# A change to a kernel

A Trainium2 kernel in raw Bass. Each change is traced through the code before it is run; then its result is given, and at the end why.

## The inputs

From the reference program:

~~~python
D_MODEL = 1024
BATCH = 1
SEQ = 1024
DEPTH = 1
ATTN_HEADS = 4
ATTN_QK_DIM = 64
ATTN_V_DIM = 2 * ATTN_QK_DIM
ATTN_WIDTH = ATTN_HEADS * ATTN_V_DIM
QK_COLS = ATTN_HEADS * ATTN_QK_DIM
Q_BLOCK = 128
CONV_WIDTH = D_MODEL // 4
CONV_KERNEL = 31
SSM_WIDTH = D_MODEL // 4
SSM_GROUP = 16
SSM_GROUPS = SSM_WIDTH // SSM_GROUP
SSM_STATE = 64
MIX_WIDTH = ATTN_WIDTH + CONV_WIDTH + SSM_WIDTH
IN_COLS = 4 * QK_COLS + ATTN_WIDTH + 2 * CONV_WIDTH + SSM_WIDTH
REL_BUCKETS = 32
REL_MAX_EXACT = REL_BUCKETS // 2
REL_MAX_DIST = 128
N_EXPERT_GROUPS = 4
EXPERTS_PER_GROUP = 8
N_EXPERTS = N_EXPERT_GROUPS * EXPERTS_PER_GROUP
TOP_K_IN_GROUP = 2
EXPERT_FF = D_MODEL // 2
MOE_BLOCK = 256
RMS_EPS = 1e-6
LN_EPS = 1e-5
kernel_name = "hymba_diffattn_conformer_s5_hmoe"
~~~

The reference program's inputs, by name, type and shape:

~~~text
x: float32 [1, 1024, 1024]
rel_bias: float32 [32, 4]
ln1_g: float32 [1, 1024]
w_in: float32 [1, 1024, 2304]
lam_q1: float32 [1, 64]
lam_k1: float32 [1, 64]
lam_q2: float32 [1, 64]
lam_k2: float32 [1, 64]
subln_g: float32 [1, 128]
conv_w: float32 [1, 31, 256]
conv_b: float32 [1, 256]
conv_ln_g: float32 [1, 256]
conv_ln_b: float32 [1, 256]
ssm_lam_re: float32 [1, 16, 64]
ssm_lam_im: float32 [1, 16, 64]
ssm_log_dt: float32 [1, 16]
ssm_b_re: float32 [1, 16, 64, 16]
ssm_b_im: float32 [1, 16, 64, 16]
ssm_c_re: float32 [1, 16, 16, 64]
ssm_c_im: float32 [1, 16, 16, 64]
ssm_d: float32 [1, 256]
ssm_glu_w: float32 [1, 256, 256]
ssm_glu_b: float32 [1, 256]
w_out: float32 [1, 1024, 1024]
ln2_g: float32 [1, 1024]
group_router_w: float32 [1, 1024, 4]
group_router_b: float32 [1, 4]
expert_router_w: float32 [1, 1024, 32]
expert_router_b: float32 [1, 32]
w_gate: float32 [1, 32, 1024, 512]
w_up: float32 [1, 32, 1024, 512]
w_down: float32 [1, 32, 512, 1024]
final_g: float32 [1024]
~~~

## The kernel

This version passes the check below. Parts that the changes do not touch are left out, as marked.

~~~python
import math
from contextlib import ExitStack
import numpy as np
import concourse.bass as bass
import concourse.mybir as mybir
from concourse.mybir import ActivationFunctionType as ACT
from concourse.mybir import AluOpType as ALU
from concourse.mybir import AxisListType as AX
F32 = mybir.dt.float32
BF16 = mybir.dt.bfloat16
I32 = mybir.dt.int32
U32 = mybir.dt.uint32
P = 128
D = 1024
L = 1024
KD = D // P
NT = L // P
PROWS = 25 + 62
HEADS, DK, DV = 4, 64, 128
CH = 256
# ... lines 21 to 24 left out
NC = L // CHUNK
# ... lines 26 to 28 left out
EXPERTS, EGROUPS, EPG, FF = 32, 4, 8, 512
FK = FF // P
HALF = P // 2
MAXBLK = EXPERTS + 2 * L // HALF
EXTRA = MAXBLK - EXPERTS
AHEAD = 4
NBLK = MAXBLK + AHEAD
SLOTS = 3
SLOT = 3 * KD * FF
# ... lines 38 to 42 left out
ROUND = 12582912.0
PI = 3.1415925
CHUNKS = [(1024, "v"), (2048, "ssm"), (1280, "v"), (1792, "gate"), (1536, "a"),
# ... lines 46 to 53 left out
    return out
UNITS = units()
LAST_UNIT = {c: max(n for n, u in enumerate(UNITS) if u[0] == c) for c in range(len(CHUNKS))}
EARLY_UNITS = len(UNITS) - 2
MISC = ([("conv_to_tok", i) for i in range(4)] + [("ssm_to_ch", i) for i in range(4)]
# ... lines 59 to 65 stand in the diff
    return sum(parts(j) for j in range(k))
def tile_at(k, off):
    t, r = divmod(k - off, HEADS)
    return t if r == 0 and 0 <= t < NT else None
def unit_bank(u):
# ... lines 71 to 73 left out
def build(nc, t):
    with ExitStack() as ctx:
        def sb(name, shape, dt=F32):
            return ctx.enter_context(nc.sbuf_tensor(name, shape, dt))
        def sem(name):
            return ctx.enter_context(nc.semaphore(name))
        x2_dram = nc.dram_tensor("x2_rows", [L, D], F32, kind="Internal").ap()
        band_rows = nc.dram_tensor("band_rows", [HEADS, P, 384], F32, kind="Internal").ap()
        toep_rows = nc.dram_tensor("toep_rows", [GROUPS, GCH, 2 * P], F32, kind="Internal").ap()
        h2_dram = nc.dram_tensor("h2_rows", [L, D], F32, kind="Internal").ap()
        h2_half = h2_dram.rearrange("n (h d) -> (n h) d", h=2)
        x2_half = x2_dram.rearrange("n (h d) -> (n h) d", h=2)
        RD = sb("RD", [P, 8192])
        band = sb("band", [P, HEADS, 256])
        xr = sb("xr", [P, 1024])
        W = sb("W", [P, 40960])
# ... lines 90 to 94 left out
        RG = W[:, 32768:40960]
# ... lines 96 to 99 left out
        mixT = RD[:, :].rearrange("p (k n) -> p k n", k=KD)
# ... lines 101 to 103 left out
        x2 = RG[:, 2048:5120].rearrange("p (t n) -> p t n", t=3)
# ... lines 105 to 108 left out
        convo = RD[:, 4096:6144].rearrange("p (c n) -> p c n", c=2)
# ... lines 110 to 116 left out
        st = [RG[:, 6144:7168], RG[:, 7168:8192], RD[:, 6144:7168], RD[:, 7168:8192]]
# ... lines 118 to 121 left out
        CAR = RD[:, 0:1152].rearrange("p (a t h) -> p a t h", a=PAIRS, t=9)
        CAI = RD[:, 1152:2304].rearrange("p (a t h) -> p a t h", a=PAIRS, t=9)
        VBR = RD[:, 6144:7168].rearrange("p (a i h) -> p a i h", a=PAIRS, i=CHUNK)
        VBI = RD[:, 7168:8192].rearrange("p (a i h) -> p a i h", a=PAIRS, i=CHUNK)
        s0 = 2304
        def scratch(n):
# ... lines 128 to 130 left out
            return RD[:, s0 - n:s0]
# ... lines 132 to 152 left out
        xg = [RD[:, 512 * q:512 * q + 512] for q in range(AHEAD)]
        xgT = RD[:, 2048:2560]
        actT = RD[:, 2560:2816]
        actb = RD[:, 2816:3072]
        yb = [RD[:, 3072:3584], RD[:, 3584:4096]]
        ylast = RD[:, 4096:4608]
        ends = RD[:, 5376:5376 + EXPERTS].bitcast(I32)
        counts_i = RD[:, 5664:5671].bitcast(I32)
        cur = RD[:, 5680:5681].bitcast(U32)
        pdump = RD[:, 5690:5690 + 3 + AHEAD]
        stab = RD[:, 5408:5408 + (1 + SLOTS) * MAXBLK].bitcast(I32).rearrange("p (n b) -> p n b", n=1 + SLOTS)
        down1 = RD[:, 6144:8192].rearrange("p (k n) -> p k n", k=FK)
        upgate1 = W[:, 3 * SLOT:3 * SLOT + KD * FF].rearrange("p (k g n) -> p k g n", k=KD, g=2)
        x3 = W[:, 2 * SLOT:2 * SLOT + NT * D].rearrange("p (t n) -> p t n", t=NT)
        def slot_up(s):
            return W[:, s * SLOT:s * SLOT + KD * FF].rearrange("p (h k n) -> p h k n", h=2, k=KD // 2)
        def slot_gate(s):
            return W[:, s * SLOT + KD * FF:s * SLOT + 2 * KD * FF].rearrange("p (h k n) -> p h k n", h=2, k=KD // 2)
        def slot_down(s):
            return W[:, s * SLOT + 2 * KD * FF:(s + 1) * SLOT].rearrange("p (h k n) -> p h k n", h=2, k=FK // 2)
        r0 = 0
        def route(n):
# ... lines 175 to 177 left out
            return RD[:, r0 - n:r0]
        slot1h = route(2048).rearrange("p (r n) -> p r n", r=16)
        blk1h = route(16 * NBLK).rearrange("p (r n) -> p r n", r=16)
        bval = route(32 * NBLK).rearrange("p (r n v) -> p r n v", r=16, v=2)
        before0 = r0
# ... lines 183 to 191 left out
            RR[_name] = rr[:, _o:_o + _n]
            _o += _n
        assert _o <= 704
        def rrv(name, n=None):
# ... lines 196 to 201 stand in the diff
        pv = sb("pv", [P, PROWS])
        g1, g2k = pv[:, 0:8], pv[:, 8:16]
        g2e = sb("g2e", [P, KD])
        rw = sb("rw", [P, KD, 36])
        rbias = sb("rbias", [P, 36])
# ... lines 207 to 223 left out
        rstd2 = sb("rstd2", [P, NT])
# ... lines 225 to 235 left out
        logit = gluw[:, :, :].rearrange("p k n -> p (k n)")[:, 0:NT * 36].rearrange("p (t n) -> p t n", t=NT)
        iotai = RG[:, 0:128].bitcast(I32)
        iotaf = sb("iotaf", [P, P])
        padrow = sb("padrow", [P, 1])
        toki = RG[:, 128:136].bitcast(I32)
        tokf = sb("tokf", [P, NT])
        tabi = sb("tabi", [P, NBLK], U32)
        tabg = xr[:, 0:NBLK]
        psum = ctx.enter_context(nc.psum_tensor("psum", [P, 8, 512], F32))
        def bank(i):
            return psum[:, i, :]
# ... lines 247 to 317 left out
        misc_ev = sem("misc_ev")
# ... lines 319 to 326 left out
        x2_ok = sem("x2_ok")
# ... lines 328 to 330 left out
        h2_ok = sem("h2_ok")
        h2_out = sem("h2_out")
        h2T_ps = sem("h2T_ps")
        h2T_half = sem("h2T_half")
        h2T_ok = sem("h2T_ok")
        lg_ps = sem("lg_ps")
        lg_ok = sem("lg_ok")
        gd_ok = sem("gd_ok")
        ge_ok = sem("ge_ok")
        mm_ok = sem("mm_ok")
        rank_ps = sem("rank_ps")
# ... lines 342 to 347 stand in the diff
        cur_c = sem("cur_c")
        ex_cu = sem("ex_cu")
        ex_cd = sem("ex_cd")
        ex_xT = sem("ex_xT")
# ... lines 352 to 371 left out
        g2x = g2e[:, :].rearrange("p (h c) -> p c h", h=2).unsqueeze(3)
        fgb = band[:, :, :].rearrange("p h n -> p (h n)")
        def bc(ap, shape):
            return ap.to_broadcast(shape)
# ... lines 376 to 399 left out
        set_loads = [
# ... lines 401 to 403 left out
            (rbias[:, 0:4], t["group_router_b"].to_broadcast([P, EGROUPS])),
            (rbias[:, 4:36], t["expert_router_b"].to_broadcast([P, EXPERTS])),
# ... lines 406 to 410 left out
        def _(sp):
            def load_chunk(c):
# ... lines 413 to 419 left out
                for q in range(4):
                    col = base + CH * (q % 2) + DK * (q // 2)
                    sp.dma_start(win[:, c % 3, :, DK * q:DK * q + DK], rows[:, :, col:col + DK]).then_inc(win_in[c % 3], 16)
# ... lines 423 to 429 left out
            sp.dma_start(band_rows, bc(brow[:, :].unsqueeze(1), [HEADS, P, 384])).then_inc(band_dram, 16)
# ... lines 431 to 450 left out
            def load_up(p):
                sp.dma_start(slot_up(p % SLOTS), t["w_up"][0, expert(p)].rearrange("(h p k) n -> p h k n", h=2, p=P)).then_inc(wug_in[p % SLOTS], 16)
            def load_gate(p):
                sp.dma_start(slot_gate(p % SLOTS), t["w_gate"][0, expert(p)].rearrange("(h p k) n -> p h k n", h=2, p=P)).then_inc(wug_in[p % SLOTS], 16)
            def load_down(p):
                sp.dma_start(slot_down(p % SLOTS), t["w_down"][0, expert(p)].rearrange("(h p k) n -> p h k n", h=2, p=P)).then_inc(wd_in[p % SLOTS], 16)
# ... lines 457 to 468 left out
            for i in range(NT):
                sp.wait_ge(x2_ok, 2 * i + 2)
                sp.dma_start(x2_dram[i * P:(i + 1) * P, :], x2[:, i % 3, :]).then_inc(x2_out[i % 3], 16)
                if i + 2 < NT:
                    load_x(i + 2)
                sp.wait_ge(h2_ok, i + 1)
                sp.dma_start(h2_dram[i * P:(i + 1) * P, :].rearrange("p (k n) -> p k n", k=KD),
                             mixT[:, :, i * P:(i + 1) * P]).then_inc(h2_out, 16)
# ... lines 477 to 480 left out
                    load_gate(1)
                    load_down(1)
                    sp.dma_start(fgb, t["final_g"].rearrange("(o d) -> o d", o=1).to_broadcast([P, D])).then_inc(fg_in, 16)
            load_up(2)
# ... lines 485 to 490 stand in the diff
                return sp.value_load(ends[0:1, p:p + 1], min_val=1, max_val=MAXBLK)
            gone = {}
            for p in range(SLOTS, EXPERTS + 1):
                if p < EXPERTS:
                    gone[p] = last_of(p - SLOTS)
# ... lines 496 to 498 left out
                if p > SLOTS:
# ... lines 500 to 509 left out
        def _(pool):
            n = [0]
            def link(ins):
                n[0] += 1
                ins.then_inc(pool_c, 1)
                pool.wait_ge(pool_c, n[0])
            link(pool.memset(ident[:, :], 0.0))
            pool.affine_select(out=ident[:, :], in_=ident[:, :], compare_op=ALU.not_equal, fill=1.0, base=0,
# ... lines 518 to 532 left out
            link(pool.tensor_copy(iotaf[:, :], iotai[:, :]))
            link(pool.tensor_copy(tokf[:, :], toki[:, :]))
            link(pool.tensor_scalar(padrow[:, :], tokf[:, 0:1], float(HALF), None, ALU.is_ge))
            pool.tensor_scalar(padrow[:, :], padrow[:, :], 4.0 * L, None, ALU.add).then_inc(const_ok, 1)
            pool.wait_ge(band_in, 16)
            for h in range(HEADS):
                pool.affine_select(out=band[:, h, :], in_=band[:, h, :], compare_op=ALU.is_ge, fill=NEG / SCALE,
# ... lines 540 to 542 left out
            pool.tensor_tensor(uc, uc, bc(dbc.rearrange("p (g h) -> p g h", h=GCH).unsqueeze(2), [P, GROUPS, CHUNK, GCH]), ALU.mult).then_inc(ud_ok, 1)
# ... lines 544 to 546 left out
            for k in range(SCAN_STEPS):
                d = 1 << k
                w = [P, PAIRS, NC - d]
                pr = bc(PDR[:, k, :].unsqueeze(2), w)
                pi = bc(PDI[:, k, :].unsqueeze(2), w)
# ... lines 552 to 557 left out
                pool.tensor_tensor(a[0], a[0], a[1], ALU.subtract)
# ... lines 559 to 567 left out
            def head_scale(i):
# ... lines 569 to 571 left out
                o = mixT[:, 0:HEADS, i * P:(i + 1) * P]
                pool.tensor_tensor(o, o, bc(hrstd[:, :, i].unsqueeze(2), [P, HEADS, DV]), ALU.mult).then_inc(head_o, 1)
            for k in range(ITERS):
                i = tile_at(k, 7)
                if i is not None:
                    head_scale(i)
                i = tile_at(k, 13)
                if i is not None:
                    pool.wait_ge(ms2v_ok, i + 1)
                    pool.tensor_tensor(rstd2[:, i:i + 1], ms2v[:, i:i + 1], mhalf[:, 0:1], ALU.pow).then_inc(rstd2_ok, 1)
            pool.wait_ge(tab_ps, 1)
            pool.wait_ge(h2_out, 16 * NT)
            def gather(b):
                pool.indirect_dma_start(xg[b % AHEAD], None, h2_half,
                                        bass.IndirectOffsetOnAxis(ap=tabi[:, b:b + 1], axis=0),
                                        bounds_check=2 * L - 1, oob_is_err=False).then_inc(gather_in[b % AHEAD], 16)
            def add_rows(rows, y, done):
                pool.indirect_dma_start(x2_half, bass.IndirectOffsetOnAxis(ap=rows, axis=0), y, None,
                                        bounds_check=2 * L - 1, oob_is_err=False, compute_op=ALU.add).then_inc(done, 16)
            def block_io(b):
                pool.wait_ge(ex_xT, b + 1)
                gather(b + AHEAD)
                if b:
                    pool.wait_ge(ex_ye, b)
# ... lines 596 to 604 stand in the diff
                block_io(b)
            more = pool.value_load(counts_i[0:1, 0:1], min_val=0, max_val=EXTRA)
            def extra(k):
                if k < EXTRA:
                    with pool.If(more > k):
                        block_io(EXPERTS + k)
# ... lines 611 to 613 left out
            pool.tensor_copy(cur[:, 0:1], tabi[:, bass.ds(more + (EXPERTS - 1), 1)]).then_inc(cur_c, 1)
            got = [pool.value_load(counts_i[0:1, 1 + n:2 + n], min_val=16, max_val=16 * MAXBLK) for n in range(AHEAD + 2)]
# ... lines 616 to 629 left out
        def _(act):
            n = [0]
            def link(ins):
                n[0] += 1
                ins.then_inc(act_c, 1)
                act.wait_ge(act_c, n[0])
# ... lines 636 to 647 left out
            def evac(u):
                _, kind, i = UNITS[u]
                src = bank(unit_bank(u))
# ... lines 651 to 683 left out
            for i in range(4):
                act.wait_ge(uT_ps, i + 1)
                act.activation(UT[:, 4 * i:4 * i + 4, :].rearrange("p g c -> p (g c)"), bank(i), ACT.Copy).then_inc(uT_ev, 1)
            for i in range(4):
                act.wait_ge(wi_ps, i + 1)
                dst = (WinR, WinI)[i // 2]
                act.activation(dst[:, 4 * (i % 2):4 * (i % 2) + 4, :].rearrange("p a s -> p (a s)"), bank(i), ACT.Copy).then_inc(wi_ev, 1)
# ... lines 691 to 700 left out
            for i in range(4):
                act.wait_ge(vin_ps, i + 1)
                dst = (XR, XI)[i // 2]
                act.activation(dst[:, 4 * (i % 2):4 * (i % 2) + 4, 1:NC],
                               bank(i % 2).rearrange("p (a c) -> p a c", a=4)[:, :, 0:NC - 1], ACT.Copy).then_inc(vin_ev, 1)
# ... lines 706 to 712 left out
            def misc(n):
                kind, i = MISC[n]
                act.wait_ge(misc_ps, n + 1)
                src = bank(misc_bank(n))
                if kind == "conv_to_tok":
                    act.activation(convt[:, 2 * i:2 * i + 2, :].rearrange("p t n -> p (t n)"), src, ACT.Copy).then_inc(misc_ev, 1)
                elif kind == "ssm_to_ch":
                    c, jh = i // 2, i % 2
                    to = gT[:, c, :].rearrange("p (n j) -> p j n", j=CHUNK)[:, 4 * jh:4 * jh + 4, :]
                    act.activation(to, src.rearrange("p (j n) -> p j n", j=4), ACT.Copy).then_inc(misc_ev, 1)
                elif kind == "conv_to_ch":
                    c, half = i // 2, i % 2
                    z = convo[:, c, 512 * half:512 * half + 512]
                    act.activation(z, src, ACT.Identity, bias=lnb[:, c:c + 1], scale=lng[:, c:c + 1]).then_inc(misc_ev, 1)
                    act.wait_ge(misc_ev, n + 1)
                    act.activation(silu[:, i, :], z, ACT.Tanh, scale=0.5).then_inc(silu_t, 1)
                elif kind == "glu":
                    c, half = i // 2, i % 2
                    act.activation(glut[:, c, 512 * half:512 * half + 512], src, ACT.Tanh,
                                   bias=glub[:, c:c + 1], scale=0.5).then_inc(misc_ev, 1)
                else:
                    act.activation(mixT[:, 0:HEADS, i * P:(i + 1) * P], src.rearrange("p (h n) -> p h n", h=HEADS),
                                   ACT.Copy, scale=sg[:, 0:1]).then_inc(misc_ev, 1)
            for n_ in range(4):
                misc(n_)
# ... lines 738 to 742 left out
            for n_ in range(4, 12):
                misc(n_)
# ... lines 745 to 756 left out
            def p_evac(k, part):
# ... lines 758 to 761 left out
                act.activation(pT[k % 2][:, 4 * part:4 * part + n, :].rearrange("p k n -> p (k n)"),
                               bank(4)[:, 0:n * P], ACT.Copy).then_inc(pT_ev, 1)
            def o_evac(k):
                i, h = k // HEADS, k % HEADS
                src = bank(6)[:, 0:P]
# ... lines 767 to 770 left out
                act.activation(mixT[:, h, i * P:(i + 1) * P], src, ACT.Copy, scale=scale)
                act.activation(bank(6)[:, P:2 * P], src, ACT.Square, scale=scale, accum_out=hss[:, h, i:i + 1]).then_inc(head_ss, 1)
            act.wait_ge(conv_ok, 4)
            for k in range(ITERS):
# ... lines 775 to 789 left out
                i = tile_at(k, 8)
                if i is not None:
                    misc(FIRST_HEAD + i)
                i = tile_at(k, 12)
                if i is not None:
                    act.wait_ge(x2_ok, 2 * i + 2)
                    act.activation(mixT[:, :, i * P:(i + 1) * P], x2[:, i % 3, :].rearrange("p (c n) -> p c n", c=KD),
# ... lines 797 to 800 left out
            def tables(b):
                at = slice(b, b + 1) if isinstance(b, int) else bass.ds(b, 1)
                base = act.value_load(stab[0:1, 0, at], min_val=0, max_val=(SLOTS - 1) * SLOT)
                loads = [act.value_load(stab[0:1, 1 + n, at], min_val=1, max_val=EXPERTS) for n in range(SLOTS)]
                return base, [act.snap(v * 16) for v in loads]
            def down_copy(base, loads, used):
                for n in range(SLOTS):
# ... lines 808 to 812 left out
            def silu_gate(b):
                act.wait_ge(ex_u, b)
                act.activation(actb, bank(2)[:, 256:512], ACT.Silu).then_inc(ex_s, 1)
            def actT_evac(done):
                act.wait_ge(ex_aT, done)
                act.activation(actT, bank(1)[:, 0:256], ACT.Copy).then_inc(ex_aTe, 1)
            def y_evac(y, src, b, down, s, scat, done):
                gate = tabg[:, b:b + 1] if isinstance(b, int) else tabg[:, bass.ds(b, 1)]
# ... lines 821 to 824 left out
            def step(j, s):
# ... lines 826 to 831 left out
                if not (isinstance(b, int) and b == 0):
                    y_evac(yb[1 - s], bank(4 + (1 - s)), prev, b, 1 - s,
# ... lines 834 to 836 left out
            act.wait_ge(idx_ok, 1)
            for b in range(4):
                step(b // 2, b % 2)
            with act.Fori(2, EXPERTS // 2) as j:
# ... lines 841 to 843 left out
            def extra(k):
                if k < EXTRA:
                    with act.If(more > k):
                        step((EXPERTS + k) // 2, k % 2)
# ... lines 848 to 850 left out
            y_evac(ylast, bank(6), act.snap(more + (EXPERTS - 1)), act.snap(more + EXPERTS), 0, None, tail_y)
# ... lines 852 to 857 left out
        def _(pe):
            pe.wait_ge(const_ok, 1)
            chunk_seen = [-1]
            def unit(u, k0=0, nk=KD):
                c, kind, i = UNITS[u]
                if chunk_seen[0] != c:
                    chunk_seen[0] = c
                    before = [4 if CHUNKS[b][1] == "qk" else 1 for b in range(c % 3, c + 1, 3)]
                    pe.wait_ge(win_in[c % 3], 16 * sum(before))
# ... lines 867 to 875 left out
                out = bank(unit_bank(u))
                for k in range(k0, k0 + nk):
                    first, last = k == 0, k == KD - 1
                    if kind == "ssm":
                        ins = pe.matmul(out[:, 0:WCH], hT[:, k, i:L:CHUNK], w[:, k, :], start=first, stop=last)
# ... lines 881 to 889 left out
            pe.transpose(psum[:, 7, 0:PROWS], prow, ident[0:PROWS, 0:PROWS]).then_inc(pv_ps, 1)
            for i in range(NT):
# ... lines 892 to 894 left out
                for k in range(KD):
                    ins = pe.transpose(psum[:, 2 * (i % 2) + k // 4, P * (k % 4):P * (k % 4) + P],
                                       xt[:, i, k * P:(k + 1) * P], ident[:, :])
# ... lines 898 to 905 left out
            pe.transpose(psum[:, 1, 0:16], lrow[0:16, :], ident[0:16, 0:16])
            pe.transpose(psum[:, 1, 128:256], crow[:, 0, :], ident[:, :])
            pe.transpose(psum[:, 1, 256:384], crow[:, 1, :], ident[:, :]).then_inc(lrow_ps, 1)
# ... lines 909 to 911 left out
            for g in range(GROUPS):
                ins = pe.transpose(psum[:, g // 4, P * (g % 4):P * (g % 4) + P],
                                   uc[:, g].rearrange("p i h -> p (i h)"), ident[:, :])
# ... lines 915 to 917 left out
            for r, vb in enumerate((VBR, VBI)):
                for a in range(PAIRS):
# ... lines 920 to 922 left out
                    ins = pe.transpose(psum[:, b, P * (a % 4):P * (a % 4) + P],
                                       vb[:, a].rearrange("p i h -> p (i h)"), ident[:, :])
# ... lines 925 to 952 left out
            def misc(n):
                kind, i = MISC[n]
                if n >= 12:
                    pe.wait_ge(misc_ev, n)
                elif n >= 2:
                    pe.wait_ge(misc_ev, n - 1)
                out = bank(misc_bank(n))
                if kind == "conv_to_tok":
                    for k in range(4):
                        tt, c = 2 * i + k // 2, k % 2
                        ins = pe.transpose(out[:, P * k:P * k + P], convo[:, c, tt * P:(tt + 1) * P], ident[:, :])
                elif kind == "ssm_to_ch":
                    pe.wait_ge(gelu_ok, 1)
                    c, jh = i // 2, i % 2
                    for k in range(4):
                        ins = pe.transpose(out[:, P * k:P * k + P], yc[:, 4 * jh + k, c * P:(c + 1) * P], ident[:, :])
                elif kind == "conv_to_ch":
                    pe.wait_ge(ln_ok, 1)
                    c, half = i // 2, i % 2
                    for k in range(4):
                        ins = pe.transpose(out[:, P * k:P * k + P], convt[:, 4 * half + k, c * P:(c + 1) * P], ident[:, :])
                elif kind == "glu":
                    c, half = i // 2, i % 2
                    for k in range(2):
                        ins = pe.matmul(out, gluw[:, k, c * P:(c + 1) * P], gT[:, k, 512 * half:512 * half + 512],
                                        start=k == 0, stop=k == 1)
# ... lines 979 to 985 stand in the diff
            pe.wait_ge(conv_ev, 2)
            for n_ in range(4):
                misc(n_)
            pe.wait_ge(scan_ok, 1)
# ... lines 990 to 1003 left out
            for n_ in range(4, 12):
                misc(n_)
# ... lines 1006 to 1022 left out
            def turn(k, part):
# ... lines 1024 to 1028 left out
                for c in range(4 * part, min(4 * part + 4, i + 1)):
                    ins = pe.transpose(bank(4)[:, P * (c % 4):P * (c % 4) + P], p1[k % 3][:, c * P:(c + 1) * P], ident[:, :])
                ins.then_inc(pT_ps, 1)
            def times_v(k):
# ... lines 1033 to 1036 left out
                for c in range(i + 1):
                    ins = pe.matmul(bank(6)[:, 0:P], pT[k % 2][:, c, :], vtok[:, c, h * DV:(h + 1) * DV],
                                    start=c == 0, stop=c == i)
                ins.then_inc(o_ps, 1)
            def fill(k, part):
                if k < 4:
                    unit(EARLY_UNITS + k // 2, 4 * (k % 2) + 2 * part, 2)
                elif 8 <= k < 8 + 4 * NT:
# ... lines 1045 to 1051 left out
                    if part == 0 and own and half == 0:
                        pe.wait_ge(misc_ev, FIRST_HEAD + i + 1)
                    if part == 0 and not own and 2 * i + half:
                        pe.wait_ge(x2_ok, 2 * i + half)
                    for q in range(2):
                        c = (0 if own else 4) + 2 * part + q
                        ins = pe.matmul(bank(7), mixT[:, c, i * P:(i + 1) * P], wout[:, c, 512 * half:512 * half + 512],
# ... lines 1059 to 1078 stand in the diff
                    ins = pe.matmul(bank(5)[:, 0:36], h2T[:, c, :], rw[:, c, :], start=c == 0, stop=c == KD - 1)
                ins.then_inc(lg_ps, 1)
            for k in range(ITERS):
                if k < NI:
                    scores(k)
# ... lines 1084 to 1090 left out
                    times_v(k - 3)
                if k < 2:
                    misc(12 + 2 * k)
                    misc(13 + 2 * k)
                i = tile_at(k, 8)
# ... lines 1096 to 1105 stand in the diff
            pe.wait_ge(const_ok, 3)
            pe.matmul(bank(0)[:, 0:256], tri[:, :], mbf[:, :, :].rearrange("p t n -> p (t n)"), start=True, stop=False)
            for s in range(1, NT):
                pe.matmul(bank(0)[:, 32 * s:256], onesb[:, :], mbf[:, 0:NT - s, :].rearrange("p t n -> p (t n)"),
                          start=False, stop=s == NT - 1)
            for i in range(NT):
                ins = pe.matmul(bank(1)[:, 0:32], onesb[:, :], mbf[:, i, :], start=i == 0, stop=i == NT - 1)
            ins.then_inc(rank_ps, 1)
            for r in range(16):
                if r % 8 == 0:
                    pe.wait_ge(tab_ok, r // 8 + 1)
# ... lines 1117 to 1122 stand in the diff
                    ins = pe.transpose(bank(0)[:, P * c:P * c + P], xg[q].rearrange("p (n k) -> p k n", k=4)[:, c, :], ident[:, :])
                ins.then_inc(ex_xT, 1)
            def slot_base(b):
                at = slice(b, b + 1) if isinstance(b, int) else bass.ds(b, 1)
                return pe.value_load(stab[0:1, 0, at], min_val=0, max_val=(SLOTS - 1) * SLOT)
            def up_gate(base, part):
                for k in range(4 * part, 4 * part + 4):
                    x = xgT[:, P * (k % 4) + HALF * (k // 4):P * (k % 4) + HALF * (k // 4) + HALF]
                    near = W[:, bass.ds(base + FF * k, 2 * KD * FF)].rearrange("p (g n) -> p g n", g=2)[:, :, 0:FF // 2]
                    pe.matmul(bank(2)[0:HALF].rearrange("p (g n) -> p g n", g=2), x, near, start=k == 0, stop=k == KD - 1)
                    ins = pe.matmul(bank(2)[HALF:P], x, upgate1[:, k].rearrange("p g n -> p (g n)"), start=k == 0, stop=k == KD - 1)
                return ins
            def aT(a):
                pe.wait_ge(ex_a, a)
                for c in range(2):
                    ins = pe.transpose(bank(1)[:, P * c:P * c + P], actb.rearrange("p (n k) -> p k n", k=2)[:, c, :], ident[:, :])
# ... lines 1139 to 1150 left out
            def step(j, q):
# ... lines 1152 to 1163 left out
                if not first:
                    aT(b)
                pe.wait_ge(ex_cu, full)
                up_gate(base, 1).then_inc(ex_u, 1)
# ... lines 1168 to 1175 stand in the diff
                for q in range(4):
                    step(j, q)
            more = pe.value_load(counts_i[0:1, 0:1], min_val=0, max_val=EXTRA)
            def extra(k):
                if k < EXTRA:
                    with pe.If(more > k):
                        step((EXPERTS + k) // 4, k % 4)
# ... lines 1183 to 1185 left out
            total, last = pe.snap(more + EXPERTS), pe.snap(more + (EXPERTS - 1))
            aT(total)
            down(bank(6), last, total, None)
        @block.vector
        def _(dve):
            n = [0]
            def link(ins):
                n[0] += 1
                ins.then_inc(dve_c, 1)
                dve.wait_ge(dve_c, n[0])
# ... lines 1196 to 1202 left out
            def hT_evac(i):
                dve.wait_ge(xT_ps, i + 1)
                for b in range(2):
                    dve.tensor_tensor(hT[:, 4 * b:4 * b + 4, i * P:(i + 1) * P],
                                      bank(2 * (i % 2) + b).rearrange("p (k n) -> p k n", k=4),
                                      bc(g1[:, 4 * b:4 * b + 4].unsqueeze(2), [P, 4, P]), ALU.mult).then_inc(hT_ok, 1)
# ... lines 1209 to 1226 left out
            link(dve.tensor_tensor(lam[:, 0:1], lam[:, 3:4], lam[:, 2:3], ALU.subtract))
            dve.tensor_scalar(lam[:, 1:2], lam[:, 0:1], LAM_INIT, None, ALU.subtract).then_inc(lam_ok, 1)
# ... lines 1229 to 1231 left out
            link(dve.tensor_scalar(sv[:, 10, :], sv[:, 9, :], 1.0 / (2.0 * math.pi), ROUND, ALU.mult, ALU.add))
            link(dve.tensor_scalar(sv[:, 10, :], sv[:, 10, :], ROUND, None, ALU.subtract))
# ... lines 1234 to 1246 left out
            link(dve.tensor_scalar(sv[:, 15, :], PWR[:, 1, :], 1.0, None, ALU.subtract))
# ... lines 1248 to 1252 left out
            link(dve.tensor_tensor(sv[:, 21, :], sv[:, 18, :], sv[:, 19, :], ALU.subtract))
            dve.tensor_tensor(sv[:, 22, :], sv[:, 20, :], sv[:, 13, :], ALU.mult)
            link(dve.tensor_tensor(sv[:, 23, :], sv[:, 21, :], sv[:, 13, :], ALU.mult))
            def cmul(outr, outi, ar, ai, br, bi, t1, t2, t3, t4, neg=False):
# ... lines 1257 to 1260 left out
                dve.tensor_tensor(outr, t1, t2, ALU.add if neg else ALU.subtract)
                link(dve.tensor_tensor(outi, t3, t4, ALU.subtract if neg else ALU.add))
# ... lines 1263 to 1265 left out
            for base in (1, 2, 4):
                w = [P, base, PAIRS]
                cmul(PWR[:, base + 1:2 * base + 1, :], PWI[:, base + 1:2 * base + 1, :],
                     bc(PWR[:, base:base + 1, :], w), bc(PWI[:, base:base + 1, :], w),
# ... lines 1270 to 1277 left out
            cmul(BBR, BBI, bc(sv[:, 22, :].unsqueeze(2), w), bc(sv[:, 23, :].unsqueeze(2), w), bre, bim, *tb)
# ... lines 1279 to 1284 left out
            cmul(VBR, VBI, bc(RVR.rearrange("p t a -> p a t").unsqueeze(3), w), bc(RVI.rearrange("p t a -> p a t").unsqueeze(3), w),
                 bc(BBR.unsqueeze(2), w), bc(BBI.unsqueeze(2), w), *tv)
            dve.tensor_copy(sv[:, 20, :], sv[:, 22, :]).then_inc(vb_ok, 1)
            cmul(CAR[:, :, 1:9, :], CAI[:, :, 1:9, :],
                 bc(PWR[:, 1:9, :].rearrange("p t a -> p a t").unsqueeze(3), w),
                 bc(PWI[:, 1:9, :].rearrange("p t a -> p a t").unsqueeze(3), w),
                 bc(CAR[:, :, 0:1, :], w), bc(CAI[:, :, 0:1, :], w), *tv, neg=True)
# ... lines 1292 to 1298 left out
            for j in range(TAPS - 1, -1, -1):
                s = TAPS - 1 - j
                for c in range(2):
# ... lines 1302 to 1304 left out
                    else:
                        dve.wait_ge(tap_c, 2 * s - 1 + c)
                        ins = dve.scalar_tensor_tensor(acc[:, s:L], convh[:, c, 0:L - s], convw[:, c, j:j + 1],
                                                       acc[:, s:L], ALU.mult, ALU.add)
                    ins.then_inc(tap_c if s < TAPS - 1 else conv_ps, 1)
            dve.wait_ge(misc_ev, 4)
# ... lines 1311 to 1317 left out
            def y_add(half):
                dve.wait_ge(y_ps, half + 1)
                for r in range(2):
                    src = bank(2 * r + half).rearrange("p (g j h) -> p j g h", g=4, j=CHUNK)
# ... lines 1322 to 1327 left out
            for i in range(NT):
                ins = dve.tensor_scalar(convt[:, i, :], convt[:, i, :], lnmv[:, i, 0:1], lnr[:, i:i + 1],
                                        ALU.subtract, ALU.mult)
# ... lines 1331 to 1339 left out
            def stats(k, m):
# ... lines 1341 to 1354 left out
                if far:
                    link(dve.tensor_reduce(st_[:, 1:2], S[:, 0:far], AX.X, ALU.max))
                    ins = dve.scalar_tensor_tensor(st_[:, 2:3], st_[:, 1:2], -SCALE, st_[:, 0:1], ALU.mult, ALU.min)
                ins.then_inc(nm_ok, 1)
            def combine(k):
                nk = (k // HEADS + 1) * P
                both = smx[:, k % 2]
                dve.wait_ge(e_ok, 2 * k + 2)
                if nk > 256:
                    link(dve.tensor_tensor(both[:, :, 4:5], both[:, :, 4:5], both[:, :, 5:6], ALU.add))
                link(dve.reciprocal(rl[:, k % 8, :].unsqueeze(2), both[:, :, 4:5]))
                link(dve.scalar_tensor_tensor(both[:, 0, 6:7], rl[:, k % 8, 1:2], lam[:, 1:2], both[:, 0, 4:5], ALU.mult, ALU.mult))
                a, b = p1[k % 3][:, 0:nk], p2[k % 2][:, 0:nk]
                dve.scalar_tensor_tensor(a, b, both[:, 0, 6:7], a, ALU.mult, ALU.add).then_inc(p_ok, 1)
            def x2_half(i, half):
                cols = slice(512 * half, 512 * half + 512)
                dve.wait_ge(proj_ps, 2 * i + half + 1)
                if half == 0:
                    dve.wait_ge(xa_in[i % 2], 16 * (i // 2 + 1))
# ... lines 1374 to 1380 stand in the diff
                dve.tensor_tensor(h2T[:, 4 * b:4 * b + 4, :], bank(5).rearrange("p (k n) -> p k n", k=4),
                                  bc(g2k[:, 4 * b:4 * b + 4].unsqueeze(2), [P, 4, P]), ALU.mult).then_inc((h2T_half, h2T_ok)[b], 1)
            for k in range(ITERS):
                for half in range(2):
                    i = tile_at(k, 10 + 2 * half)
                    if i is not None:
                        x2_half(i, half)
                i = tile_at(k, 13)
# ... lines 1389 to 1394 left out
                if k == 3:
                    dve.wait_ge(misc_ev, FIRST_HEAD)
                    gl = RG[:, 2048:4096]
                    link(dve.tensor_scalar(gl, gl, 0.5, 0.5, ALU.mult, ALU.add))
                    dve.tensor_tensor(RD[:, 6144:8192], RG[:, 4096:6144], gl, ALU.mult).then_inc(ssm_ok, 1)
                    dve.wait_ge(ssm_ok, 1)
                i = tile_at(k, 7)
# ... lines 1402 to 1405 left out
                    combine(k - 1)
                i = tile_at(k, 13)
                if i is not None:
                    dve.wait_ge(rstd2_ok, i + 1)
# ... lines 1410 to 1422 stand in the diff
            dve.wait_ge(h2_out, 16 * NT)
            dve.wait_ge(const_ok, 4)
            g8, mx8, e8, me8 = (rrv(x, 64).rearrange("p (t n) -> p t n", t=NT) for x in ("g8", "mx8", "e8", "me8"))
            gi8 = rrv("gi8").bitcast(U32).rearrange("p (t n) -> p t n", t=NT)
# ... lines 1427 to 1437 left out
            link(dve.tensor_copy(g8[:, :, 0:4], logit[:, :, 0:4]))
# ... lines 1439 to 1443 left out
            dve.tensor_tensor(gdif, logit[:, :, 0:4], bc(mx8[:, :, 0:1], [P, NT, 4]), ALU.subtract)
            for r in range(2):
                ins = dve.tensor_scalar(tokv[:, 8 * r:8 * r + 8], tokf[:, :], 2.0, 2.0 * L * r - 4.0 * L, ALU.mult, ALU.add)
            link(ins)
            link(dve.tensor_copy(gix.unsqueeze(2), gi8[:, :, 0:1]))
            link(dve.tensor_tensor(goh, bc(gix.unsqueeze(2), [P, NT, 4]), bc(iotaf[:, 0:4].unsqueeze(1), [P, NT, 4]), ALU.is_equal))
            es4 = esel.rearrange("p (t g n) -> p t g n", t=NT, g=4)
            link(dve.tensor_tensor(es4, logit[:, :, 4:36].rearrange("p t (g n) -> p t g n", g=4),
                                   bc(goh.unsqueeze(3), [P, NT, 4, 8]), ALU.mult))
            link(dve.tensor_reduce(e8, es4.rearrange("p t g n -> p t n g"), AX.X, ALU.add))
# ... lines 1454 to 1456 left out
            dve.tensor_tensor(edif.unsqueeze(2), me8[:, :, 1:2], me8[:, :, 0:1], ALU.subtract).then_inc(gd_ok, 1)
# ... lines 1458 to 1460 left out
            for r in range(2):
                link(dve.tensor_copy(idx[:, r, :].unsqueeze(2), ei8[:, :, r:r + 1]))
                link(dve.scalar_tensor_tensor(idx[:, r, :], idx[:, r, :], float(EGROUPS), gix, ALU.mult, ALU.add))
            idx16 = idx.rearrange("p r t -> p (r t)")
            link(dve.tensor_tensor(MM, bc(idx16.unsqueeze(2), [P, 16, 32]), bc(iotaf[:, 0:32].unsqueeze(1), [P, 16, 32]), ALU.is_equal))
            dve.tensor_tensor(mbf, MM[:, 0:8, :], MM[:, 8:16, :], ALU.add).then_inc(mm_ok, 1)
            dve.wait_ge(ge_ok, 1)
            dve.tensor_reduce(gsum, gexp, AX.X, ALU.add)
# ... lines 1469 to 1473 left out
            dve.tensor_copy(RK[:, :, :].rearrange("p t n -> p (t n)"), bank(0)[:, 0:256])
            cnt, nb, bend, bs, ones = (ovt[:, 32 * q:32 * q + 32] for q in range(5))
            dve.memset(ones, 1.0)
            link(dve.tensor_copy(cnt, bank(1)[:, 0:32]))
            link(dve.tensor_scalar(nb, cnt, HALF / 2 - 0.5, 1.0 / HALF, ALU.add, ALU.mult))
            link(dve.tensor_scalar(nb, nb, ROUND, ROUND, ALU.add, ALU.subtract))
            link(dve.tensor_scalar(nb, nb, 1.0, None, ALU.max))
            link(dve.tensor_tensor_scan(bend, ones, nb, 0.0, ALU.mult, ALU.add))
            link(dve.tensor_tensor(bs, bend, nb, ALU.subtract))
            RK2 = RK[:, :, :]
            link(dve.scalar_tensor_tensor(RK2, bc(bs.unsqueeze(1), [P, NT, 32]), float(HALF), RK2, ALU.mult, ALU.add))
# ... lines 1485 to 1487 left out
            link(dve.tensor_reduce(row, MP, AX.X, ALU.add))
            link(dve.tensor_scalar(stp, row, HALF / 2 - 0.5, 1.0 / HALF, ALU.subtract, ALU.mult))
            link(dve.tensor_scalar(stp, stp, ROUND, ROUND, ALU.add, ALU.subtract))
            link(dve.scalar_tensor_tensor(slot, stp, -float(HALF), row, ALU.mult, ALU.add))
            gates = gate.rearrange("p r t -> p (r t)")
            for r in range(2):
                c = slice(8 * r, 8 * r + 8)
                dve.tensor_tensor(slot1h[:, c, 0:HALF], bc(slot[:, c].unsqueeze(2), [P, 8, HALF]), bc(iotaf[:, 0:HALF].unsqueeze(1), [P, 8, HALF]), ALU.is_equal)
                dve.tensor_tensor(slot1h[:, c, HALF:P], bc(slot[:, c].unsqueeze(2), [P, 8, HALF]), bc(iotaf[:, 0:HALF].unsqueeze(1), [P, 8, HALF]), ALU.is_equal)
# ... lines 1497 to 1533 stand in the diff
                loads = [dve.value_load(stab[0:1, 1 + n, at], min_val=1, max_val=EXPERTS) for n in range(SLOTS)]
                return base, [dve.snap(v * 32) for v in loads]
            def act_mul(done):
                dve.wait_ge(ex_s, done)
                dve.tensor_tensor(actb, bank(2)[:, 0:256], actb, ALU.mult).then_inc(ex_a, 1)
            def step(j, s):
# ... lines 1540 to 1546 left out
                for n in range(SLOTS):
                    dve.wait_ge(wug_in[n], loads[n])
                if not first:
                    dve.wait_ge(ex_u, b)
                src = W[:, bass.ds(base, 2 * KD * FF)].rearrange("p (g k n) -> p g k n", g=2, k=KD)[:, :, :, FF // 2:FF]
                dst = upgate1.rearrange("p k g n -> p g k n")
                dve.tensor_copy(dst[:, :, 0:4], src[:, :, 0:4]).then_inc(ex_cu, 1)
                dve.wait_ge(ex_xT, b1)
# ... lines 1555 to 1560 stand in the diff
                for s in range(2):
                    step(j, s)
            more = dve.value_load(counts_i[0:1, 0:1], min_val=0, max_val=EXTRA)
            def extra(k):
                if k < EXTRA:
                    with dve.If(more > k):
                        step((EXPERTS + k) // 2, k % 2)
# ... lines 1568 to 1570 left out
            act_mul(dve.snap(more + EXPERTS))
# ... lines 1572 to 1592 left out
def kernel(**inputs):
# ... lines 1594 to 1602 left out
    t["out"] = nc.dram_tensor("out", (1, L, D), F32, kind="ExternalOutput").ap()
# ... lines 1604 to 1606 left out
~~~

## The check

Each version is built for the chip and then run in the instruction-level simulator with its race detector on. The run must end, and the outputs must be finite and agree with the reference within bounds. A version can fail by a data race, a semaphore race, a deadlock, NaN or inf, wrong values, a read of memory that it has not written, or a refusal by the build. The simulator fills memory that was never written with NaN and refuses most reads of bytes that still belong to an earlier tile.

## Change 1, to the kernel above

~~~diff
--- before.py
+++ after.py
@@ -59,7 +59,7 @@
         + [("conv_to_ch", i) for i in range(4)] + [("glu", i) for i in range(4)] + [("head", i) for i in range(NT)])
 FIRST_HEAD = MISC.index(("head", 0))
 NI = HEADS * NT
-ITERS = 4 * (NT - 1) + 18
+ITERS = 4 * (NT - 1) + 16
 def parts(k):
     return 1 if k // HEADS < 4 else 2
 def parts_before(k):
@@ -196,6 +196,7 @@
             return RR[name]
         mbf = route(128).bitcast(BF16).rearrange("p (t n) -> p t n", t=NT)
         ovt = route(448)
+        col = ovt[:, 204:214]
         ident = sb("ident", [P, P])
         tri = sb("tri", [P, P], BF16)
         onesb = sb("onesb", [P, P], BF16)
@@ -342,6 +343,9 @@
         tab_ok = sem("tab_ok")
         tab_ps = sem("tab_ps")
         idx_ok = sem("idx_ok")
+        ids_ok = sem("ids_ok")
+        col_ok = sem("col_ok")
+        col_ps = sem("col_ps")
         wug_in = [sem(f"wug_in{i}") for i in range(SLOTS)]
         wd_in = [sem(f"wd_in{i}") for i in range(SLOTS)]
         gather_in = [sem(f"gather_in{i}") for i in range(AHEAD)]
@@ -485,6 +489,7 @@
             load_gate(2)
             for s in range(3):
                 sp.wait_ge(x2_out[s], 16 * ((NT - 1 - s) // 3 + 1))
+            sp.wait_ge(h2T_ps, 2 * NT)
             load_down(2)
             sp.wait_ge(idx_ok, 1)
             def last_of(p):
@@ -596,9 +601,10 @@
                     if b >= 2:
                         pool.wait_ge(scat_out[b % 2], 16 * (b // 2))
                     add_rows(tabi[:, b - 1:b], yb[(b - 1) % 2], scat_out[(b - 1) % 2])
-            pool.wait_ge(idx_ok, 1)
+            pool.wait_ge(ids_ok, 1)
             for b in range(AHEAD):
                 gather(b)
+            pool.wait_ge(idx_ok, 1)
             for s in range(3):
                 pool.wait_ge(x2_out[s], 16 * ((NT - 1 - s) // 3 + 1))
             for b in range(EXPERTS):
@@ -979,7 +985,7 @@
                 else:
                     pe.wait_ge(head_o, i + 1)
                     if i >= 2:
-                        pe.wait_ge(h2T_ok, i - 1)
+                        pe.wait_ge(lg_ok, i - 1)
                     for h in range(HEADS):
                         ins = pe.transpose(out[:, P * h:P * h + P], mixT[:, h, i * P:(i + 1) * P], ident[:, :])
                 ins.then_inc(misc_ps, 1)
@@ -1059,20 +1065,19 @@
                                         start=c == 4, stop=c == 3)
                     if own and part == 1:
                         ins.then_inc(proj_ps, 1)
-            def h2_turn(i, b):
+            def x2_turn(i, b):
                 if b == 0:
-                    pe.wait_ge(h2_ok, i + 1)
+                    pe.wait_ge(x2_ok, 2 * i + 2)
                     pe.wait_ge(misc_ev, FIRST_HEAD + min(i + 2, NT))
                 else:
                     pe.wait_ge(h2T_half, i + 1)
                 if i:
                     pe.wait_ge(lg_ok, i)
                 for c in range(4):
-                    ins = pe.transpose(bank(5)[:, P * c:P * c + P], mixT[:, 4 * b + c, i * P:(i + 1) * P], ident[:, :])
+                    ins = pe.transpose(bank(5)[:, P * c:P * c + P], x2[:, i % 3, P * (4 * b + c):P * (4 * b + c) + P], ident[:, :])
                 ins.then_inc(h2T_ps, 1)
             def logits(i):
                 pe.wait_ge(h2T_ok, i + 1)
-                pe.wait_ge(misc_ev, FIRST_HEAD + min(i + 3, NT))
                 if i == 0:
                     pe.wait_ge(rw_in, 32)
                 for c in range(KD):
@@ -1096,10 +1101,10 @@
                 if i is not None:
                     misc(FIRST_HEAD + i)
                 for b in range(2):
-                    i = tile_at(k, 14 + b)
+                    i = tile_at(k, 13 + b)
                     if i is not None:
-                        h2_turn(i, b)
-                i = tile_at(k, 17)
+                        x2_turn(i, b)
+                i = tile_at(k, 15)
                 if i is not None:
                     logits(i)
             pe.wait_ge(mm_ok, 1)
@@ -1117,6 +1122,11 @@
                 ins = pe.matmul(bank(2)[:, 0:2 * NBLK], slot1h[:, r, :], bval[:, r].rearrange("p n v -> p (n v)"),
                                 start=r == 0, stop=r == 15)
             ins.then_inc(tab_ps, 1)
+            pe.wait_ge(col_ok, 1)
+            for n_ in range(1 + SLOTS):
+                ins = pe.matmul(bank(7)[0:1, MAXBLK * n_:MAXBLK * (n_ + 1)], col[0:MAXBLK, n_:n_ + 1], ident[0:MAXBLK, 0:MAXBLK],
+                                start=True, stop=True)
+            ins.then_inc(col_ps, 1)
             def xT(q, got):
                 pe.wait_ge(gather_in[q], got)
                 for c in range(4):
@@ -1168,8 +1178,8 @@
                 xT((q + 1) % AHEAD, got)
                 if not first:
                     down(bank(4 + (1 - q % 2)), prev, b, None if isinstance(freed, int) and freed <= 0 else freed)
+            xT(0, 16)
             pe.wait_ge(idx_ok, 1)
-            xT(0, 16)
             for b in range(4):
                 step(0, b)
             with pe.Fori(1, EXPERTS // 4) as j:
@@ -1374,7 +1384,7 @@
                     if i >= 3:
                         dve.wait_ge(x2_out[i % 3], 16 * (i // 3))
                 dve.tensor_tensor(x2[:, i % 3, cols], bank(7), xa[:, i % 2, cols], ALU.add).then_inc(x2_ok, 1)
-            def h2_turned(i, b):
+            def x2_turned(i, b):
                 dve.wait_ge(h2T_ps, 2 * i + b + 1)
                 if i and b == 0:
                     dve.wait_ge(lg_ok, i)
@@ -1410,13 +1420,13 @@
                     dve.tensor_scalar(mixT[:, :, i * P:(i + 1) * P], x2[:, i % 3, :].rearrange("p (c n) -> p c n", c=KD),
                                       rstd2[:, i:i + 1], None, ALU.mult).then_inc(h2_ok, 1)
                 for b in range(2):
-                    i = tile_at(k, 14 + b)
+                    i = tile_at(k, 13 + b)
                     if i is not None:
-                        h2_turned(i, b)
-                i = tile_at(k, 17)
+                        x2_turned(i, b)
+                i = tile_at(k, 15)
                 if i is not None:
                     dve.wait_ge(lg_ps, i + 1)
-                    dve.tensor_tensor(logit[:, i, :], bank(5)[:, 0:36], rbias[:, :], ALU.add).then_inc(lg_ok, 1)
+                    dve.scalar_tensor_tensor(logit[:, i, :], bank(5)[:, 0:36], rstd2[:, i:i + 1], rbias[:, :], ALU.mult, ALU.add).then_inc(lg_ok, 1)
             for s in range(3):
                 dve.wait_ge(x2_out[s], 16 * ((NT - 1 - s) // 3 + 1))
             dve.wait_ge(lg_ok, NT)
@@ -1497,37 +1507,38 @@
                 link(dve.tensor_tensor(blk1h[:, c], bc(stp[:, c].unsqueeze(2), [P, 8, NBLK]), bc(iotaf[:, 0:NBLK].unsqueeze(1), [P, 8, NBLK]), ALU.is_equal))
                 dve.tensor_tensor(bval[:, c, :, 0], blk1h[:, c], bc(tokv[:, c].unsqueeze(2), [P, 8, NBLK]), ALU.mult)
                 dve.tensor_tensor(bval[:, c, :, 1], blk1h[:, c], bc(gates[:, c].unsqueeze(2), [P, 8, NBLK]), ALU.mult).then_inc(tab_ok, 1)
+            below = ovt[:, 170:202]
+            pos, third = col[:, 4:5], col[:, 5:6]
+            link(dve.tensor_scalar(below, bend, tokf[:, 0:1], None, ALU.is_le))
+            link(dve.tensor_reduce(pos, below, AX.X, ALU.add))
+            link(dve.tensor_scalar(pos, pos, float(EXPERTS - 1), None, ALU.min))
+            dve.tensor_scalar(third, pos, 1.0, 1.0 / SLOTS, ALU.subtract, ALU.mult)
+            dve.tensor_scalar(col[:, 2:3], pos, 1.0, 1.0 / SLOTS, ALU.add, ALU.mult)
+            link(dve.tensor_scalar(col[:, 3:4], pos, 1.0 / SLOTS, None, ALU.mult))
+            dve.tensor_scalar(third, third, ROUND, ROUND, ALU.add, ALU.subtract)
+            link(dve.tensor_scalar(col[:, 2:4], col[:, 2:4], ROUND, ROUND, ALU.add, ALU.subtract))
+            dve.tensor_scalar(col[:, 2:4], col[:, 2:4], 1.0, None, ALU.max)
+            dve.tensor_scalar(col[:, 1:2], third, 1.0, None, ALU.add)
+            link(dve.scalar_tensor_tensor(third, third, -float(SLOTS), pos, ALU.mult, ALU.add))
+            dve.tensor_scalar(col[:, 0:1], third, float(SLOT), None, ALU.mult).then_inc(col_ok, 1)
+            dve.wait_ge(tab_ps, 1)
+            tab = bank(2)[:, 0:2 * NBLK].rearrange("p (n v) -> p v n", v=2)
+            both = RD[:, 0:2 * NBLK].rearrange("p (n b) -> p n b", n=2)
+            link(dve.tensor_scalar(both[:, 1, :], tab[:, 0, :], padrow[:, 0:1], None, ALU.add))
+            link(dve.tensor_scalar(both[:, 0, :], both[:, 1, :], 2.0 * L - 0.5, -2.0 * L, ALU.is_ge, ALU.mult))
+            dve.tensor_tensor(tabi[:, :], both[:, 0, :], both[:, 1, :], ALU.add).then_inc(ids_ok, 1)
             nn = ovt[:, 160:166]
             dve.tensor_tensor(nn[:, 0:4], bc(bend[:, 31:32], [P, 4]), iotaf[:, 0:4], ALU.subtract)
             link(dve.scalar_tensor_tensor(nn[:, 4:6], iotaf[:, 2:4], -1.0, bc(bend[:, 31:32], [P, 2]), ALU.mult, ALU.add))
             dve.tensor_scalar(nn[:, 0:4], nn[:, 0:4], 7.0 - 1.5, 0.25, ALU.add, ALU.mult)
             link(dve.tensor_scalar(nn[:, 4:6], nn[:, 4:6], 2.0 - 0.5, 0.5, ALU.add, ALU.mult))
             link(dve.tensor_scalar(nn, nn, ROUND, ROUND, ALU.add, ALU.subtract))
-            pos, third = ovt[:, 170:170 + MAXBLK], ovt[:, 240:240 + MAXBLK]
-            lds = ovt[:, 310:310 + 2 * MAXBLK].rearrange("p (n b) -> p n b", n=2)
-            before = RD[:, before0:before0 + MAXBLK * EXPERTS].rearrange("p (b n) -> p b n", b=MAXBLK)
-            link(dve.tensor_tensor(before, bc(bend.unsqueeze(1), [P, MAXBLK, EXPERTS]), bc(iotaf[:, 0:MAXBLK].unsqueeze(2), [P, MAXBLK, EXPERTS]), ALU.is_le))
-            link(dve.tensor_reduce(pos, before, AX.X, ALU.add))
-            link(dve.tensor_scalar(pos, pos, float(EXPERTS - 1), None, ALU.min))
             dve.tensor_copy(ends, bend)
             dve.tensor_scalar(counts_i[:, 1:7], nn, 16.0, None, ALU.mult)
             dve.tensor_scalar(counts_i[:, 0:1], bend[:, 31:32], float(EXPERTS), None, ALU.subtract)
-            link(dve.tensor_scalar(third, pos, 1.0, 1.0 / SLOTS, ALU.subtract, ALU.mult))
-            link(dve.tensor_scalar(third, third, ROUND, ROUND, ALU.add, ALU.subtract))
-            dve.tensor_scalar(stab[:, 1, :], third, 1.0, None, ALU.add)
-            link(dve.scalar_tensor_tensor(third, third, -float(SLOTS), pos, ALU.mult, ALU.add))
-            dve.tensor_scalar(stab[:, 0, :], third, float(SLOT), None, ALU.mult)
-            dve.tensor_scalar(lds[:, 0, :], pos, 1.0, 1.0 / SLOTS, ALU.add, ALU.mult)
-            link(dve.tensor_scalar(lds[:, 1, :], pos, 1.0 / SLOTS, None, ALU.mult))
-            link(dve.tensor_scalar(lds, lds, ROUND, ROUND, ALU.add, ALU.subtract))
-            link(dve.tensor_scalar(stab[:, 2:4, :], lds, 1.0, None, ALU.max))
-            dve.wait_ge(tab_ps, 1)
-            tab = bank(2)[:, 0:2 * NBLK].rearrange("p (n v) -> p v n", v=2)
-            both = RD[:, 0:2 * NBLK].rearrange("p (n b) -> p n b", n=2)
-            link(dve.tensor_scalar(both[:, 1, :], tab[:, 0, :], padrow[:, 0:1], None, ALU.add))
-            link(dve.tensor_scalar(both[:, 0, :], both[:, 1, :], 2.0 * L - 0.5, -2.0 * L, ALU.is_ge, ALU.mult))
-            dve.tensor_tensor(tabi[:, :], both[:, 0, :], both[:, 1, :], ALU.add)
-            dve.tensor_copy(tabg[:, :], tab[:, 1, :]).then_inc(idx_ok, 1)
+            dve.tensor_copy(tabg[:, :], tab[:, 1, :])
+            dve.wait_ge(col_ps, 1)
+            dve.tensor_copy(stab[0:1].rearrange("p n b -> p (n b)"), bank(7)[0:1, 0:(1 + SLOTS) * MAXBLK]).then_inc(idx_ok, 1)
             def tables(b):
                 at = slice(b, b + 1) if isinstance(b, int) else bass.ds(b, 1)
                 base = dve.value_load(stab[0:1, 0, at], min_val=0, max_val=(SLOTS - 1) * SLOT)
@@ -1555,6 +1566,7 @@
                 dve.tensor_tensor(xgT.rearrange("p (c h n) -> p c h n", c=4, h=2), bank(0).rearrange("p (c h n) -> p c h n", c=4, h=2),
                                   bc(g2x, [P, 4, 2, HALF]), ALU.mult).then_inc(ex_xTe, 1)
                 dve.tensor_copy(dst[:, :, 4:8], src[:, :, 4:8]).then_inc(ex_cu, 1)
+            dve.wait_ge(idx_ok, 1)
             step(0, 0)
             step(0, 1)
             with dve.Fori(1, EXPERTS // 2) as j:
~~~

### Trace

1. Inventory of the hunks.
 - `ITERS` goes from 46 to 44.
 - `col = ovt[:, 204:214]` is new, with semaphores `ids_ok`, `col_ok`, `col_ps`.
 - SP waits `h2T_ps >= 2 * NT` before `load_down(2)`.
 - Pool starts the first gathers on `ids_ok`; the `idx_ok` wait moves behind them.
 - PE `misc("head")` waits `lg_ok` instead of `h2T_ok`.
 - `h2_turn` becomes `x2_turn`: source `x2[:, i % 3]`, bank 5, offsets 13 and 14. `logits` moves to offset 15 and loses a `misc_ev` wait.
 - PE gains four matmuls into bank 7; `xT(0, 16)` moves ahead of `idx_ok`.
 - DVE: `x2_turned` at 13/14, and logit evacuation scaled by `rstd2` at 15.
 - DVE: table building per partition in `below` and `col`, `stab` copied from bank 7, and a `wait_ge(idx_ok, 1)` before `step(0, 0)`.

2. Loop bound. The deepest printed offset is now 15. For t=7, k = 28+15 = 43, and range(44) ends at 43. Tile 7's turns fall at 41 and 42. Every printed stage still runs.

3. Algebra of the logits. Old: transpose of x2·rstd, times g2, times rw, plus bias. New: transpose of x2, times g2, times rw, then `bank(5) * rstd2[:, i:i+1] + rbias`. The factor is per token, and tokens are the partitions of bank 5's logit output, so it commutes. Chunk c of `mixT` held x2 columns 128c..128c+127, and `x2[:, i % 3, P * (4 * b + c) ...]` takes the same columns. Only rounding differs. One PSUM tensor, one SBUF tensor and an SBUF pointer scalar are legal on VectorE.

4. Is `rstd2` present at the read? DVE executes `dve.wait_ge(rstd2_ok, i + 1)` at k=4i+13, before the evacuation at 4i+15. It is.

5. Bank 5 around tile i on PE, supposing the heads share it as the waits suggest (the body of `misc_bank` is left out). Head i+1 comes at 4i+12, `x2_turn(i,0)` at 4i+13, `x2_turn(i,1)` at 4i+14, `logits(i)` at 4i+15, head i+2 at 4i+16.
 - 4i+13 waits `misc_ev >= FIRST_HEAD + i + 2`, the evacuation of head i+1.
 - 4i+14 waits `h2T_half >= i+1`.
 - 4i+15 waits `h2T_ok >= i+1`.
 - Head i+2 waits `lg_ok >= i+1`.
 Does the removed wait for head i+2 leave a hole? That head now follows `logits(i)`, so nothing of it is in the bank. Keeping the wait would have been a deadlock. For the last tiles no further head exists and `min(i+2, NT)` caps the value at 8.

6. Can these waits close a cycle? PE at 4i+13 needs `x2_ok` 2i+2, from DVE's `x2_half(i,1)` at 4i+12. That needs `proj_ps` 2i+2, raised from `fill`, whose index lines are partly left out but unchanged. The printed range 8..39 gives four iterations per tile, ending at 4i+11. Head i+2 at 4i+16 needs DVE's evacuation at 4i+15, which needs `lg_ps` from PE at 4i+15. For i=0 that is k=16 against 15; for head 7, k=36 against 35. The replaced wait pointed at DVE's k=4i+15 as well, so the distance is the same. No cycle appears.

7. Reuse of `x2`. PE now reads `x2[:, i % 3]`. Tile i+3 is written by DVE at 4i+22 and 4i+24. DVE passed `dve.wait_ge(h2T_ps, 2 * i + b + 1)` at 4i+13 and 4i+14, so PE's reads are complete. Tile 0 against tile 3: waits at k=13 and 14, write at k=22.

8. Reuse after the loop. SLOT = 12288, so slot 2's down part is W[32768:36864] = RG[0:4096], over x2's RG[2048:5120]. SP now waits `h2T_ps >= 16`, the total of 8×2 increments. DVE's and ACT's reads were covered by SP's `h2_ok` waits. `load_up(2)` and `load_gate(2)` end at W[32768] and miss x2. Dropping that new wait would have been a race; it is there. `upgate1`, W[36864:40960], is written by DVE itself after its own `h2T_ps` waits.

9. `h2T` reuse. DVE writes b=0 of tile i after waiting `lg_ok >= i`; its evacuation of tile i−1 waited `lg_ps >= i`, so the logits matmuls have finished. `logit` lies in `gluw`, last read by glu at k<2.

10. Table values. MAXBLK = 64, NBLK = 68. `tokf[:, 0:1]` is the partition number, as `padrow`'s `is_ge HALF` test shows. `below[p, n] = bend[n] <= p` and the sum is the old `pos` for block p. Trials: pos=0 gives third round(−1/3)=0; pos=2 gives 0; pos=3 gives 1. Column 1 is third+1, column 0 is (pos−3·third)·SLOT, columns 2 and 3 are max(round((pos+1)/3),1) and max(round(pos/3),1). These are the old stab rows 0 to 3.

11. Same-engine dependencies on DVE. The Trainium skill's VectorE page says a same-engine read after write needs a semaphore. `below` is linked once and `pos` twice. `third` and column 2 are followed by a linked column 3. Rounded `third` is followed by a linked rounding of 2:4. The max and `col[:, 1:2]` read only linked data, and column 0 reads linked `third`. `col_ok` sits on the last write of an in-order engine. Spaces in `ovt`: 0:160, nn 160:166, below 170:202, col 204:214; disjoint and inside 448.

12. Matmuls. `col[0:64, n:n+1]` has K=64, M=1; `ident[0:64, 0:64]` has N=64. Output row 0 column b is col[b, n]. The largest value, 24576, is exact in any plausible fp32 path. Do four `start=True` matmuls in bank 7 harm each other? The PSUM page says only bits are cleared, not data, and each is a complete group at its own columns. Columns 0:256 are all written before `col_ps`. Earlier bank 7 output was read by DVE before `col_ok`.

13. `stab` on partition 0 only. The printed readers all use `stab[0:1, ...]`. The flattened view has 256 elements, matching RD[5408:5664]. DVE's own value loads follow the new `idx_ok` wait, needed because the last write is not linked. `ends`, `counts_i` and `tabg` precede the `idx_ok` instruction in DVE order.

14. Early gathers. `xg` covers RD[0:2048], exactly `slot1h`. PE's reads finish at `tab_ps`, and DVE waits on that before writing `both` in RD[0:136]. `ids_ok` comes after `both` is read. Pool waits `ids_ok`, then writes. Skipped padding rows retain finite earlier bytes. `h2_out` was waited; `add_rows` still follows `idx_ok` and the `x2_out` waits.

15. Early `xT(0, 16)`. It overwrites bank 0, whose rank output was copied to RK before `tab_ok`. DVE may be reading bank 2 or 7 meanwhile; PE is on bank 0, a different bank. PE enters `step` and bank 2 only after `idx_ok`, behind the `tabg` read.

16. Late overlays. ACT writes to `down1`, RD[6144:8192], possibly over `ovt`. Those follow `idx_ok`, which follows `col_ps`, so PE's read of `col` is over. The exact base of `ovt` depends on left-out routing lines. The old code kept `bend` in it live across the 2048-wide `before` area and read its scratch while writing `stab`, which argues against an overlap of `ovt` with either of those two.

17. Progress at the end: DVE raises `col_ok` before waiting `tab_ps` and `col_ps`; PE issues table matmuls, then column matmuls, then waits for a gather that needs only `ids_ok`. No cycle.

18. Weighing. No fault survives. The riskiest new access is PE's read of `x2` against `load_down(2)`, closed by `sp.wait_ge(h2T_ps, 2 * NT)`, and against tile i+3, closed by `dve.wait_ge(h2T_ps, 2 * i + b + 1)`. What remains is rounding near a routing tie and the left-out layout lines. The forecast is a pass.

Verdict before the run: it passes the check (chance of passing: 85 in 100).

### Result

The version passed the check. It also gave the right result on a Trainium2 chip.

## Why change 1 passed

A near version failed with a data race:

~~~text
RaceCondition: Single-core race (core 0)
WRITE(W) without proper synchronization with prior op READ(W) which is PE instruction #1310, but this WRITE is only synchronized with PE instructions through #1309. The current op is SDMA packets on HWDGE queue of SP (qSPDynamicHW) engines 0,1,2,3,4,5,6,7,8,9,10,11,12,13,14,15 (#81 on engine 0).
Prior Instruction I-6620 :  PE Matmult wait:S[lg_ok]>=7 out=[dt.float32@psum_set+2560:[[4096, 128], [1, 128]]] in=[dt.float32@ident_set:[[128, 128], [1, 128]], dt.float32@W_set+35840:[[40960, 128], [1, 128]]] start_tensor_calc=True stop_tensor_calc=True is_transpose=True tile_size=(128, 128) tile_position=(0, 0) 
[cut]
~~~

From that version to this one:

~~~diff
--- before.py
+++ after.py
@@ -490,4 +490,5 @@
             for s in range(3):
                 sp.wait_ge(x2_out[s], 16 * ((NT - 1 - s) // 3 + 1))
+            sp.wait_ge(h2T_ps, 2 * NT)
             load_down(2)
             sp.wait_ge(idx_ok, 1)
@@ -1566,4 +1567,5 @@
                                   bc(g2x, [P, 4, 2, HALF]), ALU.mult).then_inc(ex_xTe, 1)
                 dve.tensor_copy(dst[:, :, 4:8], src[:, :, 4:8]).then_inc(ex_cu, 1)
+            dve.wait_ge(idx_ok, 1)
             step(0, 0)
             step(0, 1)
~~~

The riskiest place is PE's new read of `x2`. `x2_turn` transposes `x2[:, i % 3, ...]`, whereas `h2_turn` read `mixT`. The x2 ring is W[34816:37888], and `load_down(2)` writes W[32768:36864], which covers ring slots 0 and 1.

SP's older waits, `x2_out` and `h2_ok`, cover the stores and the DVE and ACT reads, but not tile 7's transposes. `sp.wait_ge(h2T_ps, 2 * NT)` waits for all 16 increments, so every transpose has finished before the load.

The near version lacks that line. Its message names a PE transpose waiting for `lg_ok` >= 7, so i = 7, reading W+35840. That is ring slot 7 % 3 = 1, column 0, with output at psum+2560, which is bank 5. The racing write is a DMA on SP's queue to W. `load_down(2)` is the likely one, since its range contains 35840. The rule comes from the message: the write was synchronized with PE only through #1309, and the read is #1310.

Ring slot 2 becomes `upgate1`, written by DVE after its own `h2T_ps` waits. The other differing line, DVE's `idx_ok` wait before `step(0, 0)`, guards its value loads of `stab` after an unlinked write. The message does not reach it, and its absence alone was not run.

The trace in hindsight. Step 8 decided it: it placed the down part of slot 2 at W[32768:36864], found the overlap with x2, and said that dropping the `h2T_ps` wait would be a race. The near run confirms this. Recounts agree: 8×2 = 16 increments, tile 7 logits at k = 43, tile 3 writes at k = 22 and 24, and `stab` at RD[5408:5664]. Step 13 also gave the reason for the second differing line. Steps 5, 6 and 16 rested partly on left-out lines (`misc_bank`, `fill`, the base of `ovt`). The pass shows no race or deadlock there in the simulator, and the chip result was right. The rounding doubt in step 18 is settled for the tested inputs.

To carry over. When an engine's read is moved to a different buffer, list every later write to those bytes, DMA prefetches into an overlay included, and check that each is ordered after that engine's last read, for instance by a wait on a semaphore that this read raises.
